# A change to a kernel

A Trainium2 kernel in Tile for eight cores. Each change is traced through the code before it is run; then its result is given, and at the end why.

## The inputs

From the reference program:

~~~python
D_MODEL = 1024
BATCH = 1
SEQ = 2048
DEPTH = 1
GRID_W = 64
CTX_LEN = 256
EXPAND = 2
D_MIX = EXPAND * D_MODEL
D_A = D_MIX // 2
D_B = D_MIX - D_A
HA_HEADS = 8
HA_DK = 128
HA_DV = D_A // HA_HEADS
A_QK = HA_HEADS * HA_DK
HB_HEADS = 8
HB_DK = 128
HB_DV = D_B // HB_HEADS
B_QK = HB_HEADS * HB_DK
CONV_K = 3
CONV_CH = 2 * B_QK + D_B
CHUNK = 64
NORM_EPS = 1e-6
COL_SIZES = (A_QK, A_QK, A_QK, D_A, D_A, B_QK, B_QK, D_B, D_B, 2 * HB_HEADS, 2 * HB_HEADS)
N_IN = 3 * A_QK + 2 * D_A + 2 * B_QK + 2 * D_B + 4 * HB_HEADS
kernel_name = "hybrid_hgrn2_gdn_flow_block"
_drawn_inputs = setup_float32
def setup_float32(seed: int = 0) -> dict:
    key = jax.random.key(0)
    ks = jax.random.split(key, 16)
    f32 = jnp.float32
    nrm = lambda k, shape, s: s * jax.random.normal(k, shape, f32)
    x = nrm(ks[0], (BATCH, SEQ, D_MODEL), 1.0)
    c = nrm(ks[1], (BATCH, D_MODEL), 1.0)
    ctx = nrm(ks[2], (BATCH, CTX_LEN, D_MODEL), 1.0)
    c_ctx = nrm(ks[3], (D_MODEL,), 1.0)
    norm_w = 1.0 + nrm(ks[4], (DEPTH, D_MODEL), 0.02)
    ada_w = nrm(ks[5], (DEPTH, D_MODEL, 3 * D_MODEL), 0.5 * D_MODEL ** -0.5)
    ada_b = nrm(ks[6], (DEPTH, 3 * D_MODEL), 0.01)
    w_in = nrm(ks[7], (DEPTH, D_MODEL, N_IN), D_MODEL ** -0.5)
    conv_w = nrm(ks[8], (DEPTH, CONV_K, CONV_K, CONV_CH), 1.0 / CONV_K)
    hg_lb_logits = nrm(ks[9], (DEPTH + 1, 2, A_QK), 0.5)
    gdn_a_log = jnp.log(jax.random.uniform(ks[10], (DEPTH, 2, HB_HEADS), f32, 1.0, 16.0))
    dt = jnp.exp(jax.random.uniform(ks[11], (DEPTH, 2, HB_HEADS), f32, math.log(1e-3), math.log(1e-1)))
    gdn_dt_bias = dt + jnp.log(-jnp.expm1(-dt))
    ha_norm_w = 1.0 + nrm(ks[12], (DEPTH, HA_HEADS, HA_DV), 0.02)
    hb_norm_w = 1.0 + nrm(ks[13], (DEPTH, HB_HEADS, HB_DV), 0.02)
    w_out = nrm(ks[14], (DEPTH, D_MIX, D_MODEL), D_MIX ** -0.5)
    final_norm_w = 1.0 + nrm(ks[15], (D_MODEL,), 0.02)
    return {"x": x, "c": c, "ctx": ctx, "c_ctx": c_ctx, "norm_w": norm_w, "ada_w": ada_w,
            "ada_b": ada_b, "w_in": w_in, "conv_w": conv_w, "hg_lb_logits": hg_lb_logits,
            "gdn_a_log": gdn_a_log, "gdn_dt_bias": gdn_dt_bias, "ha_norm_w": ha_norm_w,
            "hb_norm_w": hb_norm_w, "w_out": w_out, "final_norm_w": final_norm_w}
def setup_float32(seed=0):
    import zlib
    import numpy as np
    out = dict(_drawn_inputs(seed))
    spreads = {}
    factors = {'ctx': 8.0,
     'c_ctx': 8.0,
     'norm_w': 8.0,
     'ada_b': 7.03,
     'hg_lb_logits': 8.0,
     'ha_norm_w': 8.0,
     'hb_norm_w': 8.0,
     'final_norm_w': 2.864}
    for name, (base, spread) in spreads.items():
        noise = np.random.default_rng([zlib.crc32(name.encode()), seed]).standard_normal(out[name].shape)
        drawn = base * np.exp(spread * noise) if base else spread * noise
        out[name] = jnp.asarray(drawn.astype(out[name].dtype))
    for name, factor in factors.items():
        out[name] = (out[name] * factor).astype(out[name].dtype)
    return out
def setup_inputs():
    return {k: jnp.asarray(v).astype(jnp.bfloat16) for k, v in setup_float32(0).items()}
~~~

## The kernel

This version passes the check below. Parts that the changes do not touch are left out, as marked.

~~~python
import numpy as np
import ml_dtypes
from concourse import mybir, bass
from concourse.kernels.custom_comms.mesh import tile_mesh_allgather_device, tile_mesh_alltoall_device
from concourse.kernels.custom_comms.operand import DstId, remote_transfer
from concourse.libnrt import PhysicalAddress, get_dma_mask_from_physical, logical_to_physical_core_id
F32 = mybir.dt.float32
BF = mybir.dt.bfloat16
ALU = mybir.AluOpType
ACTF = mybir.ActivationFunctionType
AX = mybir.AxisListType
EPS = 1e-6
GROUPS = [list(range(8))]
def input_shard_spec():
    return {"ada_w": (None, None, ("core_a", "core_b", "hbm"))}
def _consts():
    i = np.arange(128)
# ... lines 18 to 20 left out
    gt = (i[:, None] > i[None, :])
    lt = (i[:, None] < i[None, :])
    full = []
    full += [eye, le, ge, gt, lt]
    ones = np.ones((128, 128), bool)
    full += [ones, 2 * eye]
    full = np.stack(full, 1).astype(np.float32)
    s = (i % 32)[:, None]
    t = np.arange(32)[None, :]
    comp = []
    for l in (0, 1, 2, 4, 8, 16):
        if l == 0:
            m = (s == t)
            comp.append(np.stack([m, m], 1))
        else:
            f = ((s // l) % 2 == 0) & (t // l == s // l + 1)
            b = ((t // l) % 2 == 0) & (s // l == t // l + 1)
            comp.append(np.stack([f, b], 1))
    comp = np.stack(comp, 1).astype(np.float32)
    blk = ((i // 32)[:, None, None] == np.arange(4)[None, :, None]) & np.ones((1, 1, 32), bool)
    blk = blk.reshape(128, 128).astype(np.float32)
    return np.concatenate([full.reshape(128, -1), comp.reshape(128, -1), blk], 1).astype(ml_dtypes.bfloat16)
def bc(ap, axis, shape):
    return ap.unsqueeze(axis).broadcast_to(shape)
def kernel(tc, ins, outs):
# ... lines 46 to 51 left out
    def pool(name, **kw):
        p = tc.tile_pool(name=name, **kw)
        ctxpools.append(p)
        return p.__enter__()
    def closepool():
        ctxpools.pop().__exit__(None, None, None)
    class _Clock:
# ... lines 59 to 62 left out
        def op(self, e, cost):
            st = max(self.eng.get(e, 0.0), self.cur if self.last not in (None, e) else self.base)
            if self.last == e:
                st = max(st, self.base)
# ... lines 67 to 71 left out
    clk.base = 0.0
# ... lines 73 to 77 left out
    class _Eng:
        def __init__(self, e, key, fix, rate):
            self._e, self._k, self._f, self._r = e, key, fix, rate
        def __getattr__(self, nm):
            fn = getattr(self._e, nm)
            def call(*a, **kw):
# ... lines 84 to 86 left out
                if kw.get("func") in (ACTF.Tanh, ACTF.Exp, ACTF.Ln):
                    lookups.append(x.ins)
# ... lines 89 to 91 left out
        def matmul(self, out, l, r, **kw):
            c = _n(out) / 2300.0
            if l.dtype == F32:
                c *= 4
            clk.op("pe", max(c, 0.03))
            return nc.tensor.matmul(out, l, r, **kw)
# ... lines 98 to 100 left out
    V = _Eng(nc.vector, "dve", 0.1, 1 / 960.0)
    S = _Eng(nc.scalar, "act", 0.2, 1 / 1200.0)
    G = _Eng(nc.gpsimd, "pool", 0.1, 1.9 / 1200.0)
    T = _PE()
    posted = {}
    PACE = 0.6
    lookups = []
    class Stream:
        def __init__(self, gen, prio, ahead=0):
            self.gen, self.prio, self.ready, self.done, self.wait = gen, prio, 0.0, False, ()
            self.ahead = ahead
    def post(*keys):
        for k in keys:
            posted[k] = max(clk.cur, clk.base)
    def run(streams, until=None):
        now = clk.eng.get("pe", 0.0)
        while True:
# ... lines 118 to 132 left out
            clk.base = max(x.ready, 0.0)
            clk.cur, clk.last = clk.base, None
# ... lines 135 to 147 left out
            elif isinstance(r, tuple):
# ... lines 149 to 154 left out
    pers = pool("pers", bufs=1)
# ... lines 156 to 159 left out
    ps, pj, ch, hgp, cvp = _pst("ps", 2), _pst("pj", 2), _pst("ch", 2), _pst("hgp", 1), _pst("cvp", 1)
    cst = pers.tile([128, NCST], BF, name="cst")
    rowa = pers.tile([19, 128], BF, name="rowa")
    nc.scalar.dma_start(out=rowa[0:8, :], in_=ins["c"][0].rearrange("(k p) -> k p", p=128))
    nc.sync.dma_start(out=rowa[8:16, :], in_=ins["c_ctx"][:].rearrange("(k p) -> k p", p=128))
    nc.sync.dma_start(out=cst[:], in_=cst_d[:, :])
    nc.scalar.dma_start(out=rowa[16:19, :], in_=ins["ada_b"][0].rearrange("(k p) -> k p", p=128)[bass.ds(pid * 3, 3), :])
    C = lambda k: cst[:, k * 128:(k + 1) * 128]
    I_BF = C(0)
    ONES = C(5)
# ... lines 170 to 173 left out
    epsc = pers.tile([128, 2], F32, name="epsc")
    V.memset(epsc[:, 0:1], 4 * EPS)
    V.memset(epsc[:, 1:2], 65536 * EPS)
    mh = pers.tile([128, 4], F32, name="mh")
    G.memset(mh[:], -0.5)
# ... lines 179 to 181 left out
    pA = pool("pA", bufs=1)
    drp = pool("drp", bufs=1, space=bass.MemoryType.DRAM)
    diag = pA.tile([128, 27, 128], BF, name="diag")
    adaw = diag[:, 0:24, :].rearrange("p (k a) n -> p k (a n)", k=8)
    nc.scalar.preload_act_table_set("exp_and_others")
    nc.scalar.dma_start(out=adaw, in_=ins["ada_w"][0].rearrange("(k p) n -> p k n", p=128))
    rows = pers.tile([41, 128], BF, name="rows")
    cw = ins["conv_w"][0].rearrange("i j c -> (i j) c")
    for b in range(3):
        nc.scalar.dma_start(out=rows[b * 9:(b + 1) * 9, :], in_=cw[:, bass.ds(pid * 128 + b * 1024, 128)])
    nc.sync.dma_start(out=rows[27:31, :], in_=ins["hg_lb_logits"][:, :, :].rearrange("l d c -> (l d) c")[:, bass.ds(pid * 128, 128)])
    nc.scalar.dma_start(out=rows[31:32, :], in_=ins["ha_norm_w"][0][bass.ds(pid, 1), :])
    nc.scalar.dma_start(out=rows[32:33, :], in_=ins["hb_norm_w"][0][bass.ds(pid, 1), :])
    nc.sync.dma_start(out=rows[33:41, :], in_=ins["norm_w"][0].rearrange("(k p) -> k p", p=128))
    W = pW.tile([128, 8, 8 * 128], BF, name="W", tag="W")
    Wtm = pA.tile([128, 8, 132], BF, name="Wtm")
    wab = pA.tile([128, 8, 32], BF, name="wab")
    w3 = ins["w_in"][0].rearrange("(k p) n -> p k n", p=128)
    WB = {"f0": 1, "f1": 2, "bk": 6, "bv": 7, "bq": 5, "q": 0, "za": 4, "zb": 8}
    wpos = {nm: n for n, nm in enumerate(WB)}
    groups = [(0, 2)] + [(2 + 4 * q, 4) for q in range(4)]
    xf = ins["x"][0]
    cf = ins["ctx"][0]
    XS = {}
    xlat = xf.rearrange("(t p) d -> p t d", p=128)
    def load_x(key, dma):
        xt = pA.tile([128, 1024], BF, name="xt", tag="xt", bufs=3)
# ... lines 209 to 219 left out
    cols = pers.tile([128, 60], F32, name="cols")
    pt = ps([128, 60], BF)
    T.transpose(pt[:, 0:19], rowa[:], I_BF[0:19, 0:19])
    V.tensor_copy(out=cols[:, 41:60], in_=pt[:, 0:19])
    sc_t = pers.tile([128, 16], F32, name="sc_t")
    S.activation(out=sc_t[:], in_=cols[:, 41:57], func=ACTF.Tanh, scale=0.5)
    sc_bf = pers.tile([128, 16], BF, name="sc_bf")
    V.scalar_tensor_tensor(out=sc_t[:], in0=sc_t[:], scalar=1.0, in1=cols[:, 41:57], op0=ALU.add, op1=ALU.mult)
    V.tensor_scalar(out=sc_bf[:], in0=sc_t[:], scalar1=0.5, scalar2=None, op0=ALU.mult)
    mine = pers.tile([128, 6], F32, name="mine")
    pm = ps([128, 6])
    for blk in range(3):
        for k in range(8):
            T.matmul(pm[:, blk * 2:blk * 2 + 2], adaw[:, k, blk * 128:(blk + 1) * 128],
                     sc_bf[:].rearrange("p (w k) -> p k w", w=2)[:, k, :], start=(k == 0), stop=(k == 7))
    mine_i = V.tensor_tensor(out=mine[:].rearrange("p (b w) -> p b w", w=2), in0=pm[:].rearrange("p (b w) -> p b w", w=2),
                    in1=bc(cols[:, 57:60], 2, [128, 3, 2]), op=ALU.add)
    every = pers.tile([128, 8, 6], F32, name="every")
    tile_mesh_allgather_device(tc, every[:], mine[:], "R p f -> S p R f", replica_groups=GROUPS)
    SYNC = mybir.DependencyInfo(mybir.DependencyClass.Sync, mybir.DependencyReason.DATA)
    late = []
    def dma_late(**kw):
        x = nc.sync.dma_start(**kw)
        tc.add_manual_dep(x.ins, mine_i.ins.name, SYNC, reason="after the gathered modulation is sent")
        late.append(x)
# ... lines 245 to 249 left out
    for nm in ("bq", "q", "za", "zb"):
        load_w(nm, dma_late)
    ab_c = pers.tile([128, 4], BF, name="ab_c")
    for d in range(2):
        nc.scalar.dma_start(out=ab_c[:, d:d + 1], in_=ins["gdn_a_log"][0][d:d + 1, bass.ds(pid, 1)].broadcast_to([128, 1]))
        nc.scalar.dma_start(out=ab_c[:, 2 + d:3 + d], in_=ins["gdn_dt_bias"][0][d:d + 1, bass.ds(pid, 1)].broadcast_to([128, 1]))
    pt2 = ps([128, 60], BF)
    T.transpose(pt2[:, 0:41], rows[:], I_BF[0:41, 0:41])
    V.tensor_copy(out=cols[:, 0:41], in_=pt2[:, 0:41])
    mod = every[:].rearrange("p r (b w) -> p (r b) w", w=2)
    sc1 = pers.tile([128, 8, 2], F32, name="sc1")
    V.tensor_scalar(out=sc1[:], in0=mod[:, 8:16, :], scalar1=1.0, scalar2=None, op0=ALU.add)
    V.tensor_tensor(out=sc1[:], in0=sc1[:], in1=bc(cols[:, 33:41], 2, [128, 8, 2]), op=ALU.mult)
    gtc = pers.tile([128, 8], F32, name="gtc")
    V.tensor_copy(out=gtc[:], in_=mod[:, 16:24, 0])
    c1 = pers.tile([128, 2], F32, name="c1")
    V.tensor_tensor(out=c1[:], in0=cols[:, 27:29], in1=cols[:, 29:31], op=ALU.subtract)
    S.activation(out=c1[:], in_=c1[:], func=ACTF.Tanh, scale=0.5)
    c1n = pers.tile([128, 2], F32, name="c1n")
    V.tensor_scalar(out=c1n[:], in0=c1[:], scalar1=0.25, scalar2=-0.25, op0=ALU.mult, op1=ALU.add)
    V.tensor_scalar(out=c1[:], in0=c1[:], scalar1=-0.25, scalar2=0.25, op0=ALU.mult, op1=ALU.add)
    V.tensor_copy(out=Wtm[:, :, 128:132], in_=wab[:].rearrange("p k (j h) -> p k j h", h=8)[:, :, :, bass.ds(pid, 1)].rearrange("p k j o -> p k (j o)"))
    za = pers.tile([128, 2048], BF, name="za")
    zb = pers.tile([128, 2048], BF, name="zb")
    qP = [pers.tile([128, 2048], BF, name=f"qp{d}") for d in range(2)]
    kT = [pers.tile([128, 18, 128], BF, name=f"ktr{d}") for d in range(2)]
    tot = [pers.tile([128, 18], F32, name=f"tot{d}") for d in range(2)]
    PA = pers.tile([128, 16, 128], BF, name="PA")
    va = pers.tile([128, 18, 128], BF, name="va")
    vb = pers.tile([128, 18, 128], BF, name="vb")
    qb = pers.tile([128, 2048], BF, name="qb")
    kb = pers.tile([128, 2304], BF, name="kb")
    qde = pers.tile([128, 2, 2048], BF, name="qde")
    kd = pers.tile([128, 2, 18, 128], BF, name="kd")
    PG = [pers.tile([128, 16, 128], BF, name=f"pg{d}") for d in range(2)]
    PARTS = [list(range(6 * i, 6 * i + 6)) for i in range(3)]
    XT = pers.tile([128, 18, 2, 128], BF, name="XT")
    WN = pers.tile([128, 2, 18, 128], BF, name="WN")
# ... lines 288 to 290 left out
        return pers.tile([128, 2, n], F32, name=nm)
    ab = pers.tile([128, 18, 4], F32, name="ab")
    beta, g, eb, nb, ed, dl, al, aab, br, br2, red = (col(x) for x in ("beta", "g", "eb", "nb", "ed", "dl", "al", "aab", "br", "br2", "red"))
    gs = pers.tile([128, 2, 2, 18], BF, name="gs")
# ... lines 295 to 299 left out
    V.tensor_scalar(out=c1f[:], in0=c1[:], scalar1=-1.0, scalar2=1.0, op0=ALU.mult, op1=ALU.add)
    V.tensor_copy(out=abf[:], in_=ab_c[:])
    S.activation(out=na[:], in_=abf[:, 0:2], func=ACTF.Exp)
    negi = pers.tile([128, 128], BF, name="negi")
    V.tensor_scalar(out=negi[:], in0=I_BF, scalar1=-1e30, scalar2=None, op0=ALU.mult)
    V.memset(XT[:], 0.0)
    imgs = {}
    for nm in ("bk", "bv", "bq"):
        im = pA.tile([128, 34, 66], BF, name="im" + nm)
        G.memset(im[:], 0.0)
        imc = None
        if nm != "bq":
            imc = pA.tile([128, 258], BF, name="imc" + nm)
            G.memset(imc[:], 0.0)
        imgs[nm] = (im, imc)
    for t in range(27):
        V.tensor_scalar(out=diag[:, t, :], in0=I_BF, scalar1=cols[:, t:t + 1], scalar2=None, op0=ALU.mult)
    HT = {}
    def norm_tiles(keys, hT, w):
        n = len(keys)
        xs = [XS[k] for k in keys]
        ss = pA.tile([128, 4], F32, name="ss", tag="ss", bufs=2)
        for j in range(n):
            S.activation(out=hT[:, 8 * j // n:8 * j // n + 8 // n, :].rearrange("p a b -> p (a b)"), in_=xs[j][:], func=ACTF.Square, accum_out=ss[:, j:j + 1])
        yield None
        rr = pA.tile([128, 4], F32, name="rr", tag="rr", bufs=2)
        V.tensor_scalar(out=ss[:, 0:n], in0=ss[:, 0:n], scalar1=1024 * EPS, scalar2=None, op0=ALU.add)
        G.tensor_tensor(out=rr[:, 0:n], in0=ss[:, 0:n], in1=mh[:, 0:n], op=ALU.pow)
# ... lines 328 to 331 left out
        for k in range(8):
            p = pj([128, n * 128], BF)
            for j in range(n):
                T.transpose(p[:, j * 128:(j + 1) * 128], xs[j][:, k * 128:(k + 1) * 128], I_BF)
            dst = hT[:, k, :]
            if k % 2 == 0:
                S.activation(out=dst, in_=p[:], func=ACTF.Identity, bias=mod[:, k, w:w + 1], scale=sc1[:, k, w:w + 1])
# ... lines 339 to 341 left out
    def gather_h(stg, gis):
        hb = pW.tile([128, 8, 8, 128], BF, name="hb", tag="hb", bufs=1)
        tile_mesh_allgather_device(tc, hb[:].rearrange("p r k t -> p r (k t)"), stg[:].rearrange("p k t -> p (k t)"), "R p f -> S p R f", replica_groups=GROUPS)
        for gi in gis:
            HT[gi] = hb
    def g_x():
        stg = pA.tile([128, 8, 128], BF, name="stg", tag="stg", bufs=1)
        yield from norm_tiles([2], stg, 0)
        gather_h(stg, (1, 2))
        hT = pA.tile([128, 8, 256], BF, name="hT", tag="hT", bufs=1)
        HT[0] = hT
        yield from norm_tiles([0, 1], hT, 1)
        post(("x", 0))
        yield 3.0
        post(("x", 1), ("x", 2))
        load_x(3, dma_late)
        stg = pA.tile([128, 8, 128], BF, name="stg", tag="stg", bufs=1)
        yield from norm_tiles([3], stg, 0)
        yield (("pd", 2),)
        gather_h(stg, (3, 4))
        yield 8.0
        post(("x", 3), ("x", 4))
# ... lines 364 to 372 left out
    def proj(nm, gi):
# ... lines 374 to 376 left out
        for k in range(8):
            o = p[:] if gi == 0 else p[:].rearrange("p (s t) -> p s t", s=4)
            T.matmul(o, W[:, k, n * 128:(n + 1) * 128], hslice(gi, k), start=(k == 0), stop=(k == 7))
        return p
    def silu2(dst, p, n):
        sl = pA.tile([128, 512], F32, name="sl", tag="sl", bufs=2)
        S.activation(out=sl[:, 0:n], in_=p, func=ACTF.Tanh, scale=0.5)
        V.scalar_tensor_tensor(out=dst, in0=sl[:, 0:n], scalar=1.0, in1=p, op0=ALU.add, op1=ALU.mult)
    FA, KA, QA = {}, {}, {}
    def g_proj():
        for gi in range(5):
# ... lines 388 to 390 left out
            for nm in ("bk", "bv", "bq"):
# ... lines 392 to 395 left out
                if gi == 0:
                    S.copy(out=imc[:, 1:257], in_=p[:])
                else:
# ... lines 399 to 401 left out
                    S.copy(out=dst, in_=src)
                yield PACE
            post(("im", gi))
            for j0 in range(0, nt, 2):
                p = pj([128, 2, 132])
                for j in range(2):
                    for k in range(8):
                        T.matmul(p[:, j, :], htile(gi, j0 + j, k), Wtm[:, k, :], start=(k == 0), stop=(k == 7))
                i0 = t0 + j0
                S.copy(out=va[:, i0:i0 + 2, :], in_=p[:, :, 0:128])
                V.tensor_copy(out=ab[:, i0:i0 + 2, :], in_=p[:, :, 128:132])
                yield PACE
            post(("tm", gi))
            if gi >= 1:
                yield (("h1", gi - 1),)
            if gi >= 2:
                yield (("hg", gi - 2),)
            FA[gi], KA[gi] = [], []
            for d in range(2):
                p = proj(f"f{d}", gi)
                th = pA.tile([128, 512], F32, name=f"th{d}", tag=f"th{d}", bufs=1)
                ka = pA.tile([128, 512], BF, name=f"ka{d}", tag=f"ka{d}", bufs=2)
                S.activation(out=th[:, 0:n], in_=p[:], func=ACTF.Tanh, scale=0.5)
                V.tensor_scalar(out=ka[:, 0:n], in0=th[:, 0:n], scalar1=c1n[:, d:d + 1], scalar2=c1[:, d:d + 1], op0=ALU.mult, op1=ALU.add)
                V.tensor_scalar(out=th[:, 0:n], in0=th[:, 0:n], scalar1=c1[:, d:d + 1], scalar2=c1f[:, d:d + 1], op0=ALU.mult, op1=ALU.add)
                FA[gi].append(th)
                KA[gi].append(ka)
                yield PACE
            if gi:
                p = proj("q", gi)
                qa = pA.tile([128, 512], BF, name="qa", tag="qa", bufs=2)
                silu2(qa[:], p[:], 512)
                QA[gi] = qa
            post(("f", gi))
            yield PACE
            if gi:
                o = (gi - 1) * 512
                for nm, dst in (("za", za), ("zb", zb)):
# ... lines 440 to 442 left out
            post(("pd", gi))
    def conv_raw(nm, base, gi, dst):
        n = groups[gi][1] * 128
        im, imc = imgs[nm]
        p = cvp([128, n])
        if gi == 0:
            for j in range(3):
                T.matmul(p[:], diag[:, base + 3 + j, :], imc[:, j:j + 256], start=(j == 0), stop=(j == 2))
        else:
            r0 = (gi - 1) * 8
            for t in range(9):
                T.matmul(p[:].rearrange("p (r c) -> p r c", c=64), diag[:, base + t, :],
                         im[:, r0 + t // 3:r0 + t // 3 + 8, t % 3:t % 3 + 64], start=(t == 0), stop=(t == 8))
        silu2(dst, p[:], n)
    def g_conv():
        for gi, need in ((0, 0), (1, 2), (2, 3), (3, 4), (4, 4)):
# ... lines 459 to 464 left out
            y2 = pA.tile([128, 512], BF, name="cy2", tag="cy2", bufs=1)
            V.tensor_tensor(out=y2[:, 0:n], in0=kv, in1=kv, op=ALU.mult)
            y = pA.tile([128, 512], BF, name="cy", tag="cy", bufs=1)
            conv_raw("bv", 18, gi, y[:, 0:n])
            yield 0
            p2 = cvp([128, 4])
            for j in range(nt):
                T.matmul(p2[:, j:j + 1], y2[:, j * 128:(j + 1) * 128], ONES[:, 0:1], start=True, stop=True)
            s4 = pA.tile([128, 4], F32, name="s4", tag="s4", bufs=2)
            V.tensor_scalar(out=s4[:, 0:nt], in0=p2[:, 0:nt], scalar1=4 * EPS, scalar2=None, op0=ALU.add)
            G.tensor_tensor(out=rk[:, t0:t0 + nt], in0=s4[:, 0:nt], in1=mh[:, 0:nt], op=ALU.pow)
            V.scalar_tensor_tensor(out=irk[:, t0:t0 + nt], in0=rk[:, t0:t0 + nt], scalar=0.5, in1=s4[:, 0:nt], op0=ALU.mult, op1=ALU.mult)
            yield 0
            if gi:
                conv_raw("bq", 0, gi, qb[:, o - 256:o - 256 + n])
                yield 0
            p = cvp([128, nt, 128], BF)
            for j in range(nt):
                T.transpose(p[:, j, :], y[:, j * 128:(j + 1) * 128], I_BF)
            V.tensor_tensor(out=vb[:, t0:t0 + nt, :], in0=p[:], in1=bc(irk[:, t0:t0 + nt], 2, [128, nt, 128]), op=ALU.mult)
            yield 0
            post(("cv", gi))
    def g_gates(pt_):
        lo, hi = PARTS[pt_][0], PARTS[pt_][-1] + 1
        yield tuple(("tm", q) for q in ((0, 1), (2, 3), (3, 4))[pt_])
        n = hi - lo
        R = slice(lo, hi)
        abT = ab[:, lo:hi, :].rearrange("p i j -> p j i")
        A_, B_ = al[:, :, R], aab[:, :, R]
        S.activation(out=beta[:, :, R], in_=abT[:, 2:4, :], func=ACTF.Tanh, scale=0.5)
        V.tensor_scalar(out=beta[:, :, R], in0=beta[:, :, R], scalar1=0.5, scalar2=0.5, op0=ALU.mult, op1=ALU.add)
        V.tensor_tensor(out=A_, in0=abT[:, 0:2, :], in1=bc(abf[:, 2:4], 2, [128, 2, n]), op=ALU.add)
        V.scalar_tensor_tensor(out=B_, in0=A_, scalar=-1.0, in1=A_, op0=ALU.mult, op1=ALU.max)
        S.activation(out=B_, in_=B_, func=ACTF.Exp, scale=-1.0)
        S.activation(out=B_, in_=B_, func=ACTF.Ln, bias=1.0)
        V.tensor_scalar(out=A_, in0=A_, scalar1=0.0, scalar2=None, op0=ALU.max)
        V.tensor_tensor(out=A_, in0=A_, in1=B_, op=ALU.add)
        V.scalar_tensor_tensor(out=g[:, :, R], in0=A_, scalar=-1.0, in1=bc(na[:], 2, [128, 2, n]), op0=ALU.mult, op1=ALU.mult)
        V.tensor_copy(out=gs[:, 0, :, R], in_=g[:, :, R])
        V.tensor_tensor(out=gs[:, 1, :, R], in0=g[:, :, R], in1=gs[:, 0, :, R], op=ALU.subtract)
        yield None
        for d in range(2):
            cum, aft = (C(1), C(3)) if d == 0 else (C(2), C(4))
            p = ps([128, 3, 6])
            for w, m_ in enumerate((cum, aft, ONES)):
                for e in range(2):
                    T.matmul(p[:, w, 0:n], m_, gs[:, e, d, R], start=(e == 0), stop=(e == 1))
            S.activation(out=eb[:, d, R], in_=p[:, 0, 0:n], func=ACTF.Exp)
            S.activation(out=ed[:, d, R], in_=p[:, 1, 0:n], func=ACTF.Exp)
            S.activation(out=dl[:, d, R], in_=p[:, 2, 0:n], func=ACTF.Exp)
            V.tensor_scalar(out=nb[:, d, R], in0=p[:, 0, 0:n], scalar1=-1.0, scalar2=None, op0=ALU.mult)
        yield None
        post(("gt", pt_))
    def grp(c):
        return 0 if c < 2 else (c - 2) // 4 + 1
    def g_dec():
        for pt_ in range(3):
            H = PARTS[pt_]
            yield (("gt", pt_),)
            for c0 in H[::2]:
                cs = (c0, c0 + 1)
                R = slice(c0, c0 + 2)
                yield tuple({("cv", grp(c)) for c in cs})
# ... lines 528 to 530 left out
                def lograte(masked):
                    p = ps([128, 2, 2, 128])
                    for d in range(2):
                        for s_, c in enumerate(cs):
                            for e in range(2):
                                T.matmul(p[:, d, s_, :], gs[:, e, d, c:c + 1].broadcast_to([128, 128]), C(1 + d), start=(e == 0), stop=(e == 1 and not masked))
                            if masked:
                                T.matmul(p[:, d, s_, :], negi[:], C(3 + d), start=False, stop=True)
                    return p
                if c0 >= 2:
                    o = (c0 - 2) * 128
                    pq = lograte(False)
                    S.activation(out=qde[:, :, o:o + 256], in_=pq[:].rearrange("p d s t -> p d (s t)"), func=ACTF.Exp)
                    G.tensor_tensor(out=qde[:, :, o:o + 256], in0=qde[:, :, o:o + 256], in1=bc(qb[:, o:o + 256], 1, [128, 2, 256]), op=ALU.mult)
                dec = pA.tile([128, 2, 2, 128], BF, name="dec", tag="dec", bufs=2)
                pe = lograte(True)
                for d in range(2):
                    for s_, c in enumerate(cs):
                        S.activation(out=dec[:, d, s_, :], in_=pe[:, d, s_, :], func=ACTF.Exp, bias=nb[:, d, c:c + 1])
                yield None
                for s_, c in enumerate(cs):
                    pk = ps([128, 2, 128])
                    kc = kb[:, c * 128:(c + 1) * 128]
                    T.matmul(pk[:, 0, :], kc, kc, start=True, stop=True)
                    if c >= 2:
                        T.matmul(pk[:, 1, :], kc, qb[:, (c - 2) * 128:(c - 1) * 128], start=True, stop=True)
                    for d in range(2):
                        V.scalar_tensor_tensor(out=kd[:, d, c, :], in0=pk[:, 0, :], scalar=br2[:, d, c:c + 1], in1=dec[:, d, s_, :], op0=ALU.mult, op1=ALU.mult)
                        if c >= 2:
                            V.scalar_tensor_tensor(out=PG[d][:, c - 2, :], in0=pk[:, 1, :], scalar=rk[:, c:c + 1], in1=dec[:, d, s_, :], op0=ALU.mult, op1=ALU.mult)
                G.affine_select(out=kd[:, :, R, :], in_=kd[:, :, R, :], pattern=[[0, 2], [0, 2], [-1, 128]], compare_op=ALU.not_equal, fill=1.0, base=0, channel_multiplier=1)
                yield 0
            yield None
            post(("dec", pt_))
    def g_lanes(pt_):
        H = PARTS[pt_]
        lo, nh = H[0], len(H)
        yield (("dec", pt_),)
        NL = 8 * nh
        dA = drp.tile([128, 2, nh, 128], BF, name=f"dA{pt_}")
        for d in range(2):
            nc.sync.dma_start(out=dA[:, d], in_=kd[:, d, lo:lo + nh, :])
        P = pA.tile([128, 16, 2, 16], BF, name="laneP", tag="laneP", bufs=1)
# ... lines 574 to 577 left out
        M = pA.tile([128, 2, 16, 16], BF, name="laneM", tag="laneM", bufs=1)
        V.tensor_copy(out=M[0:NL, 0, :, :], in_=P[0:NL, :, 0, :].rearrange("p a b -> p b a"))
        V.tensor_copy(out=M[0:NL, 1, :, :], in_=P[0:NL, :, 1, :])
        R = pA.tile([128, 2, 256], F32, name="laneR", tag="laneR", bufs=1)
# ... lines 582 to 584 left out
        for m in range(15):
            n = 15 - m
            tmp = pA.tile([128, 2, 64], F32, name="laneT", tag="laneT", bufs=1)
# ... lines 588 to 592 left out
        O = pA.tile([128, 2, 16, 16], BF, name="laneO", tag="laneO", bufs=1)
        RT4 = R[:].rearrange("p d (a b) -> p d b a", b=16)
        S.copy(out=O[0:NL, 0, :, :], in_=RT4[0:NL, 0, :, :])
        V.tensor_copy(out=O[0:NL, 1, :, :], in_=R4[0:NL, 1, :, :])
# ... lines 597 to 602 left out
        post(("ln", pt_))
    I2b = bc(I2, 1, [128, 4, 128])
    def g_newton(pt_, i):
        c0 = PARTS[pt_][2 * i]
        R = slice(c0, c0 + 2)
# ... lines 608 to 611 left out
        def mm4(lf, rf, alloc=ps):
            p = alloc([128, 4, 128])
            for u, (d, c) in enumerate(U):
                T.matmul(p[:, u, :], lf(u, d, c), rf(u, d, c), start=True, stop=True)
# ... lines 616 to 619 left out
        p = ps([128, 4, 128], BF)
        for u, (d, c) in enumerate(U):
            T.transpose(p[:, u, :], XT[:, c, d, :], I_BF)
        T0 = pA.tile([128, 4, 128], BF, name="Tm", tag=f"Tm{i}", bufs=1)
        S.copy(out=T0[:], in_=p[:])
        tf = loc(T0)
        yield None
        for it in range(3):
            p = mm4(full(kd), tf)
            Y = pA.tile([128, 4, 128], BF, name="Y", tag=f"Y{i}", bufs=1)
# ... lines 630 to 632 left out
            if it < 2:
                pt2 = mm4(xf_, loc(Y))
                Tm = pA.tile([128, 4, 128], BF, name="Tm", tag=f"Tm{i}", bufs=1)
                S.copy(out=Tm[:], in_=pt2[:])
                X = pA.tile([128, 4, 128], BF, name="X", tag=f"X{i}", bufs=1) if it == 0 else None
                xo_ = X[:] if it == 0 else None
                if it == 0:
                    S.copy(out=X[:], in_=px[:])
                    xf_ = loc(X)
                else:
                    S.copy(out=XT[:, R, :, :].rearrange("p s d t -> p d s t"), in_=px[:].rearrange("p (d s) t -> p d s t", d=2))
                    xf_ = lambda u, d, c: XT[:, c, d, :]
                tf = loc(Tm)
            else:
                S.copy(out=XT[:, R, :, :].rearrange("p s d t -> p d s t"), in_=px[:].rearrange("p (d s) t -> p d s t", d=2))
            yield None
        pk = ps([128, 2, 128], BF)
        for s_ in range(2):
            c = c0 + s_
            T.transpose(pk[:, s_, :], kb[:, c * 128:(c + 1) * 128], I_BF)
        kt = pA.tile([128, 2, 128], BF, name="kt", tag="kt", bufs=2)
        S.copy(out=kt[:], in_=pk[:])
        ke = pA.tile([128, 2, 2, 128], BF, name="ke", tag="ke", bufs=1)
        shp = [128, 2, 2, 128]
        ktb = bc(kt[:], 1, shp)
        G.tensor_tensor(out=ke[:], in0=ktb, in1=bc(eb[:, :, R], 3, shp), op=ALU.mult)
        G.tensor_tensor(out=kd[:, :, R, :], in0=ktb, in1=bc(red[:, :, R], 3, shp), op=ALU.mult)
        yield None
        pw = mm4(lambda u, d, c: ke[:, d, c - c0, :], (lambda u, d, c: XT[:, c, d, :]))
        S.activation(out=WN[:, :, R, :], in_=pw[:].rearrange("p (d s) t -> p d s t", d=2), func=ACTF.Copy, scale=-1.0)
        yield None
        post(("nt", c0))
    order = [list(range(18)), [1, 0] + list(range(17, 1, -1))]
    def g_chain_b(d):
        for n in range(18):
            c = order[d][n]
            yield (("nt", c - c % 2),)
            p = ch([128, 128])
            T.matmul(p[:], XT[:, c, d, :], vb[:, c, :], start=True, stop=(n == 0))
            wn = WN[:, d, c, :]
            if n:
                T.matmul(p[:], wn, kd[:, d, order[d][n - 1], :], start=False, stop=True)
            S.activation(out=wn, in_=p[:], func=ACTF.Copy, scale=br[:, d, c:c + 1])
            yield None
            if n < 17:
                p2 = ch([128, 128])
                T.matmul(p2[:], kd[:, d, c, :], wn, start=True, stop=True)
                if n == 0:
                    V.tensor_copy(out=kd[:, d, c, :], in_=p2[:])
                    V.tensor_copy(out=Sg[d][:], in_=p2[:])
                else:
                    V.scalar_tensor_tensor(out=kd[:, d, c, :], in0=Sg[d][:], scalar=dl[:, d, c:c + 1], in1=p2[:], op0=ALU.mult, op1=ALU.add)
                    V.scalar_tensor_tensor(out=Sg[d][:], in0=Sg[d][:], scalar=dl[:, d, c:c + 1], in1=p2[:], op0=ALU.mult, op1=ALU.add)
                yield None
            post(("cb", d, c))
    def g_chain_a(d):
        for n in range(17):
            c = order[d][n]
            yield (("hg", grp(c)),)
            p2 = ch([128, 128])
            T.matmul(p2[:], kT[d][:, c, :], va[:, c, :], start=True, stop=True)
            if n == 0:
                V.tensor_copy(out=Ag[d][:], in_=p2[:])
            else:
                V.scalar_tensor_tensor(out=Ag[d][:], in0=Ag[d][:], scalar=tot[d][:, c:c + 1], in1=p2[:], op0=ALU.mult, op1=ALU.add)
            S.copy(out=kT[d][:, c, :], in_=Ag[d][:])
            yield None
            post(("ca", d, c))
    def g_hgrn():
        for gi in range(5):
# ... lines 703 to 709 left out
            if lat:
                qa = QA[gi]
                pv = PA[:, t0 - 2:t0 + 2, :]
                qv_ = [qP[d][:, oq:oq + n] for d in range(2)]
                acc = pA.tile([128, 6, 2, 4, 32], BF, name="acc", tag="acc", bufs=1)
            def compact(li, qs):
                p = hgp([128, 2, 4, 32])
                for d in range(2):
                    for j in range(4):
                        for i in range(4):
                            sl = slice(j * 128 + i * 32, j * 128 + i * 32 + 32)
                            T.matmul(p[32 * i:32 * i + 32, d, j, :], ka[d][:, sl], qs[d][:, sl], start=True, stop=True, tile_position=(0, 32 * i))
                V.tensor_tensor(out=acc[:, li], in0=p[:], in1=bc(COMP[:, li, :, :], 2, [128, 2, 4, 32]), op=ALU.mult)
            if lat:
                compact(0, [qa[:], qa[:]])
                for d in range(2):
                    V.tensor_tensor(out=qv_[d], in0=qa[:], in1=tl[d], op=ALU.mult)
            h = 1
            while h < 128:
                if lat and h <= 16:
                    compact({1: 1, 2: 2, 4: 3, 8: 4, 16: 5}[h], qv_)
                if lat and h == 32:
                    p32 = hgp([128, 4, 32])
                    for j in range(4):
                        for d in range(2):
                            for b in range(2):
                                ob = j * 128 + b * 64
                                so, to = (0, 32) if d == 0 else (32, 0)
                                pp = b * 64 + so
                                T.matmul(p32[pp:pp + 32, j, :], ka[d][:, ob + so:ob + so + 32], qv_[d][:, ob + to:ob + to + 32],
                                         start=True, stop=True, tile_position=(0, pp))
                    for b in range(4):
                        tb = b ^ 1
                        S.copy(out=pv[32 * b:32 * b + 32, :, 32 * tb:32 * tb + 32], in_=p32[32 * b:32 * b + 32, :, :])
                if lat and h == 64:
                    p64 = hgp([128, 4, 64])
                    for j in range(4):
                        for d in range(2):
                            so, to = (0, 64) if d == 0 else (64, 0)
                            T.matmul(p64[so:so + 64, j, :], ka[d][:, j * 128 + so:j * 128 + so + 64],
                                     qv_[d][:, j * 128 + to:j * 128 + to + 64], start=True, stop=True, tile_position=(0, so))
                    for b in range(2):
                        tb = b ^ 1
                        S.copy(out=pv[64 * b:64 * b + 64, :, 64 * tb:64 * tb + 64], in_=p64[64 * b:64 * b + 64, :, :])
                nb_ = n // (2 * h)
                for d in range(2):
                    tv = tl[d].rearrange("p (b two) -> p b two", two=2)
                    kv = ka[d][:, 0:n].rearrange("p (b two h) -> p b two h", two=2, h=h)
                    E, O = tv[:, :, 0:1].broadcast_to([128, nb_, h]), tv[:, :, 1:2].broadcast_to([128, nb_, h])
                    if lat:
                        qv = qv_[d].rearrange("p (b two h) -> p b two h", two=2, h=h)
                        if d == 0:
                            V.tensor_tensor(out=qv[:, :, 1, :], in0=qv[:, :, 1, :], in1=E, op=ALU.mult)
                        else:
                            V.tensor_tensor(out=qv[:, :, 0, :], in0=qv[:, :, 0, :], in1=O, op=ALU.mult)
                    if d == 0:
                        G.tensor_tensor(out=kv[:, :, 0, :], in0=kv[:, :, 0, :], in1=O, op=ALU.mult)
                    else:
                        G.tensor_tensor(out=kv[:, :, 1, :], in0=kv[:, :, 1, :], in1=E, op=ALU.mult)
                    if h == 64:
                        nt_ = tot[d][:, t0:t0 + nt]
                    else:
                        tt = pA.tile([128, 512 // (2 * h)], F32, name=f"tt{d}_{h}", tag=f"tt{d}_{h}", bufs=1)
                        nt_ = tt[:, 0:n // (2 * h)]
                    G.tensor_tensor(out=nt_, in0=tv[:, :, 0], in1=tv[:, :, 1], op=ALU.mult)
                    tl[d] = nt_
                if h == 1:
                    post(("h1", gi))
                h *= 2
                yield None
            for d in range(2):
                p = hgp([128, 4, 128], BF)
                for j in range(nt):
                    T.transpose(p[:, j, :], ka[d][:, j * 128:(j + 1) * 128], I_BF)
                S.copy(out=kT[d][:, t0:t0 + nt, :], in_=p[:, 0:nt, :])
            if lat:
                accv = acc[:].rearrange("p l d j t -> p (l d) (j t)")
                V.tensor_tensor(out=accv[:, 0:6, :], in0=accv[:, 0:6, :], in1=accv[:, 6:12, :], op=ALU.add)
                V.tensor_tensor(out=accv[:, 0:3, :], in0=accv[:, 0:3, :], in1=accv[:, 3:6, :], op=ALU.add)
                V.tensor_tensor(out=accv[:, 0, :], in0=accv[:, 0, :], in1=accv[:, 1, :], op=ALU.add)
                av = accv.rearrange("p l (j t) -> p l j t", j=4)
                for b in range(4):
                    pr = slice(32 * b, 32 * b + 32)
                    V.tensor_tensor(out=pv[pr, :, 32 * b:32 * b + 32], in0=av[pr, 0], in1=av[pr, 2], op=ALU.add)
            yield None
            post(("hg", gi))
    wo = []
    def g_wout():
        yield (("pd", 4),)
        wo3 = ins["w_out"][0].rearrange("(k p) n -> p k n", p=128)
        for m in range(2):
            w = pW.tile([128, 8, 1024], BF, name=f"wo{m}", tag=("W", "hb")[m])
            for k4 in range(2):
# ... lines 803 to 822 stand in the diff
    fnw = pC.tile([128, 1024], BF, name="fnw")
    nc.sync.dma_start(out=fnw[:], in_=ins["final_norm_w"][:].unsqueeze(0).broadcast_to([128, 1024]))
    G.tensor_scalar(out=fnw[:], in0=fnw[:], scalar1=32.0, scalar2=None, op0=ALU.mult)
    gtb = pC.tile([128, 1024], F32, name="gtb")
    def g_gtb():
        for hh in range(2):
            p = cvp([128, 512])
            for k in range(4):
                dg = pC.tile([128, 128], F32, name="dg", tag="dg", bufs=2)
                V.tensor_scalar(out=dg[:], in0=I_BF, scalar1=gtc[:, hh * 4 + k:hh * 4 + k + 1], scalar2=None, op0=ALU.mult)
                T.matmul(p[:, k * 128:(k + 1) * 128], ones32[:, 0:1].broadcast_to([128, 128]), dg[:], start=True, stop=True)
# ... lines 834 to 893 stand in the diff
            for arm in tc.SwitchCoreId([mybir.EngineType.Pool], n=256):
                me = arm.logical % 8
                ph = [logical_to_physical_core_id(arm.logical - me + r, arm.node_id_4 & 1, trn_type="TRN2") for r in range(8)]
                pa = PhysicalAddress.from_phys(ph[0])
                tcc.remote_dma_fused([remote_transfer(
                    dst_ids=[DstId(rid=pa.rid, pnc=pa.pnc)], dma_engine_mask=get_dma_mask_from_physical(ph[me], ph[0]),
                    remote_sem=recv.sem, src=src[:], dst=dst[:, me, :])])
                if me == 0:
                    n = sum(bin(get_dma_mask_from_physical(x, ph[0])).count("1") for x in ph)
                    tcc.wait_inc(recv, n, acquire=[dst[:]])
# ... lines 904 to 925 stand in the diff
                for r in range(8):
                    T.matmul(p[:], Gt[m][:, r, :], wo[m][:, r, sl], start=(r == 0), stop=(r == 7))
                t1 = pC.tile([128, 512], F32, name="t1", tag="t1", bufs=2)
                V.tensor_tensor(out=t1[:], in0=p[:], in1=gtb[:, sl], op=ALU.mult)
                V.tensor_tensor(out=xo[:, sl], in0=t1[:], in1=(xo if m else xown[:, rd])[:, sl], op=ALU.add)
                if m:
                    S.activation(out=ob[:, sl], in_=xo[:, sl], func=ACTF.Square, accum_out=s2[:, hh:hh + 1])
# ... lines 933 to 939 stand in the diff
        if rd == 0:
            yield (("a2a", 1, 0), ("a2a", 1, 1))
        else:
            yield (("of", 0),)
# ... lines 944 to 952 stand in the diff
~~~

## The check

Each version is built for the chip and then run in the instruction-level simulator with its race detector on. The run must end, and the outputs must be finite and agree with the reference within bounds. A version can fail by a data race, a semaphore race, a deadlock, NaN or inf, wrong values, a read of memory that it has not written, or a refusal by the build. The simulator fills memory that was never written with NaN and refuses most reads of bytes that still belong to an earlier tile. Tile gives a tile its slot at its first write; tiles of one tag take their slots in the order in which the code first writes them, while other ready work may be reordered; a deadlock over slots is found when the kernel is built.

## Change 1, to the kernel above

~~~diff
--- before.py
+++ after.py
@@ -803,20 +803,81 @@
                 nc.sync.dma_start(out=w[:, k4 * 4:(k4 + 1) * 4, :], in_=wo3[:, m * 8 + k4 * 4:m * 8 + (k4 + 1) * 4, :])
             wo.append(w)
         yield 0
+    wn2 = pers.tile([128, 2], F32, name="wn2")
+    V.tensor_scalar(out=wn2[:, 0:1], in0=cols[:, 31:32], scalar1=float(0.5 * np.sqrt(128.0)), scalar2=None, op0=ALU.mult)
+    V.tensor_scalar(out=wn2[:, 1:2], in0=cols[:, 32:33], scalar1=float(500.0 / np.sqrt(128.0)), scalar2=None, op0=ALU.mult)
+    hold = {}
+    def prev(d, c):
+        return order[d][order[d].index(c) - 1]
+    NOSYNC = mybir.DependencyInfo(mybir.DependencyClass.NoSync, mybir.DependencyReason.DATA)
+    pre = []
+    def g_pre():
+        yield (("gt", 2), ("dec", 2), ("pd", 4), ("cv", 4), ("hg", 4))
+        pre.append(nc.scalar.preload_act_table_set("natural_log_exp_and_others").ins)
+        for x in lookups:
+            tc.add_manual_dep(pre[0], x.name, NOSYNC, reason="table set order")
+        yield 0
+        post("pre")
+    Gt0 = [pers.tile([128, 8, 128], BF, name=f"Gt0{rd}") for rd in range(2)]
+    def ex(z, rd):
+        b = 1024 if rd == 0 else 0
+        return z[:, b:b + 1024].rearrange("p (s t) -> p s t", s=8)
+    def g_a2a0(rd):
+        yield tuple(("o", q, 0) for q in ((2, 3) if rd == 0 else (0, 1)))
+        tile_mesh_alltoall_device(tc, Gt0[rd][:], ex(za, rd), replica_groups=GROUPS)
+        yield 4.0
+        post(("a2a", rd, 0))
+    def g_out(gi, m):
+        chunks = [2 + gi * 4 + j for j in range(4)]
+        if m == 0:
+            yield ("pre",) + tuple(("ca", d, prev(d, c)) for d in range(2) for c in chunks)
+        else:
+            yield tuple(("cb", d, c) for d in range(2) for c in chunks)
+        p = (ps if m else cvp)([128, 512])
+        for j, c in enumerate(chunks):
+            sl = slice((c - 2) * 128, (c - 1) * 128)
+            po = p[:, j * 128:(j + 1) * 128]
+            if m == 0:
+                T.matmul(po, va[:, c, :], PA[:, c - 2, :], start=True, stop=False)
+                T.matmul(po, kT[0][:, prev(0, c), :], qP[0][:, sl], start=False, stop=False)
+                T.matmul(po, kT[1][:, prev(1, c), :], qP[1][:, sl], start=False, stop=True)
+            else:
+                for d in range(2):
+                    T.matmul(po, WN[:, d, c, :], PG[d][:, c - 2, :], start=(d == 0), stop=False)
+                    T.matmul(po, kd[:, d, prev(d, c), :], qde[:, d, sl], start=False, stop=(d == 1))
+        o2 = hold["pC"].tile([128, 512], BF, name="o2", tag="o2", bufs=2) if m else pA.tile([128, 512], BF, name="o2", tag="cy2", bufs=1)
+        S.activation(out=o2[:], in_=p[:], func=ACTF.Square, scale=(1.0, 7.8125)[m])
+        q2 = None
+        if m == 1:
+            q2 = hold["pC"].tile([128, 512], BF, name="q2", tag="q2", bufs=2)
+            qs = qb[:, gi * 512:(gi + 1) * 512]
+            V.tensor_tensor(out=q2[:], in0=qs, in1=qs, op=ALU.mult)
+        yield None
+        p2 = hgp([128, 512])
+        T.matmul(p2[:], ONES, o2[:], start=True, stop=(m == 0))
+        if m == 1:
+            T.matmul(p2[:], ONES, q2[:], start=False, stop=True)
+        r = hold["pC"].tile([128, 512], F32, name="orr", tag="orr", bufs=2) if m else pA.tile([128, 512], F32, name="orr", tag="th0", bufs=1)
+        x = S.activation(out=r[:], in_=p2[:], func=ACTF.Ln, bias=epsc[:, 1 - m:2 - m])
+        tc.add_manual_dep(x.ins, pre[0].name, NOSYNC, reason="table set order")
+        S.activation(out=r[:], in_=r[:], func=ACTF.Exp, scale=-0.5)
+        zz = (za, zb)[m][:, gi * 512:(gi + 1) * 512]
+        V.tensor_tensor(out=r[:], in0=r[:], in1=zz, op=ALU.mult)
+        V.scalar_tensor_tensor(out=zz, in0=p[:], scalar=wn2[:, m:m + 1], in1=r[:], op0=ALU.mult, op1=ALU.mult)
+        yield None
+        post(("o", gi, m))
     cb = [Stream(g_chain_b(d), 0) for d in range(2)]
     ca = [Stream(g_chain_a(d), 6) for d in range(2)]
     main = [Stream(g_newton(p_, i), 4) for p_ in range(3) for i in range(3)]
     main += [Stream(g_lanes(p_), 0) for p_ in range(3)] + [Stream(g_gates(p_), 1) for p_ in range(3)]
     main += [Stream(g_dec(), 3), Stream(g_x(), 1), Stream(g_hgrn(), 2), Stream(g_conv(), 3), Stream(g_proj(), 0), Stream(g_wout(), 9)]
+    main += [Stream(g_pre(), 4)] + [Stream(g_out(q, 0), 5) for q in (3, 2, 1, 0)] + [Stream(g_a2a0(rd), 5) for rd in range(2)]
     phase = []
     run(cb + main + ca, until=main)
     phase.append(1)
     closepool()
     closepool()
-    pC = pool("pC", bufs=1)
-    wn2 = pers.tile([128, 2], F32, name="wn2")
-    V.tensor_scalar(out=wn2[:, 0:1], in0=cols[:, 31:32], scalar1=float(0.5 * np.sqrt(128.0)), scalar2=None, op0=ALU.mult)
-    V.tensor_scalar(out=wn2[:, 1:2], in0=cols[:, 32:33], scalar1=float(500.0 / np.sqrt(128.0)), scalar2=None, op0=ALU.mult)
+    pC = hold["pC"] = pool("pC", bufs=1)
     xown = pC.tile([128, 2, 1024], BF, name="xown")
     for rd in range(2):
         nc.sync.dma_start(out=xown[:, rd, :], in_=xf.rearrange("(t p) d -> p t d", p=128)[:, bass.ds(pid + (8 if rd == 0 else 0), 1), :])
@@ -834,60 +895,15 @@
             S.copy(out=gtb[:, hh * 512:(hh + 1) * 512], in_=p[:])
             yield 0
         post("gtb")
-    def prev(d, c):
-        return order[d][order[d].index(c) - 1]
-    NOSYNC = mybir.DependencyInfo(mybir.DependencyClass.NoSync, mybir.DependencyReason.DATA)
-    pre = nc.scalar.preload_act_table_set("natural_log_exp_and_others").ins
-    for x in lookups:
-        tc.add_manual_dep(pre, x.name, NOSYNC, reason="table set order")
-    def g_out(gi, m):
-        chunks = [2 + gi * 4 + j for j in range(4)]
-        if m == 0:
-            yield tuple(("ca", d, prev(d, c)) for d in range(2) for c in chunks)
-        else:
-            yield tuple(("cb", d, c) for d in range(2) for c in chunks)
-        p = ps([128, 512])
-        for j, c in enumerate(chunks):
-            sl = slice((c - 2) * 128, (c - 1) * 128)
-            po = p[:, j * 128:(j + 1) * 128]
-            if m == 0:
-                T.matmul(po, va[:, c, :], PA[:, c - 2, :], start=True, stop=False)
-                T.matmul(po, kT[0][:, prev(0, c), :], qP[0][:, sl], start=False, stop=False)
-                T.matmul(po, kT[1][:, prev(1, c), :], qP[1][:, sl], start=False, stop=True)
-            else:
-                for d in range(2):
-                    T.matmul(po, WN[:, d, c, :], PG[d][:, c - 2, :], start=(d == 0), stop=False)
-                    T.matmul(po, kd[:, d, prev(d, c), :], qde[:, d, sl], start=False, stop=(d == 1))
-        o2 = pC.tile([128, 512], BF, name="o2", tag="o2", bufs=2)
-        S.activation(out=o2[:], in_=p[:], func=ACTF.Square, scale=(1.0, 7.8125)[m])
-        q2 = None
-        if m == 1:
-            q2 = pC.tile([128, 512], BF, name="q2", tag="q2", bufs=2)
-            qs = qb[:, gi * 512:(gi + 1) * 512]
-            V.tensor_tensor(out=q2[:], in0=qs, in1=qs, op=ALU.mult)
-        yield None
-        p2 = hgp([128, 512])
-        T.matmul(p2[:], ONES, o2[:], start=True, stop=(m == 0))
-        if m == 1:
-            T.matmul(p2[:], ONES, q2[:], start=False, stop=True)
-        r = pC.tile([128, 512], F32, name="orr", tag="orr", bufs=2)
-        x = S.activation(out=r[:], in_=p2[:], func=ACTF.Ln, bias=epsc[:, 1 - m:2 - m])
-        tc.add_manual_dep(x.ins, pre.name, NOSYNC, reason="table set order")
-        S.activation(out=r[:], in_=r[:], func=ACTF.Exp, scale=-0.5)
-        zz = (za, zb)[m][:, gi * 512:(gi + 1) * 512]
-        V.tensor_tensor(out=r[:], in0=r[:], in1=zz, op=ALU.mult)
-        V.scalar_tensor_tensor(out=zz, in0=p[:], scalar=wn2[:, m:m + 1], in1=r[:], op0=ALU.mult, op1=ALU.mult)
-        yield None
-        post(("o", gi, m))
     o4 = outs[0][0].rearrange("(q r p) d -> p q r d", q=2, r=8)
     of = [pC.tile([128, 8, 1024], BF, name=f"of{rd}") for rd in range(2)]
     for rd in range(2):
         nc.sync.dma_start(out=of[rd][:], in_=xf[rd * 1024:(rd + 1) * 1024, :].rearrange("(r p) d -> p r d", p=128))
     cc = []
+    def open_root():
+        cm = tc.collective(replica_groups=GROUPS, shared_outs=[of[0][:], of[1][:]], sems=2)
+        cc.extend((cm, cm.__enter__()))
     def to_root(rd, src):
-        if not cc:
-            cm = tc.collective(replica_groups=GROUPS, shared_outs=[of[0][:], of[1][:]], sems=2)
-            cc.extend((cm, cm.__enter__()))
         tcc = cc[1]
         recv, dst = tcc.sems[rd], of[rd]
         with tc.spectator_scope("to_root", notify=False):
@@ -904,22 +920,24 @@
         if rd == 1:
             cc[0].__exit__(None, None, None)
     def g_fin(rd):
-        base = 1024 if rd == 0 else 0
         gs = (2, 3) if rd == 0 else (0, 1)
-        Gt = [pC.tile([128, 8, 128], BF, name=f"Gt{m}", tag=f"Gt{m}", bufs=2) for m in range(2)]
+        Gt = [Gt0[rd], pC.tile([128, 8, 128], BF, name="Gt1", tag="Gt1", bufs=2)]
         ob = pC.tile([128, 1024], BF, name="ob", tag="ob", bufs=2)
         s2 = pC.tile([128, 2], F32, name="s2", tag="s2", bufs=2)
         ssf = pC.tile([128, 1], F32, name="ssf", tag="ssf", bufs=2)
         xo = pC.tile([128, 1024], F32, name="xo", tag="xo", bufs=2)
         for m in range(2):
-            yield tuple(("o", q, m) for q in gs)
-            tile_mesh_alltoall_device(tc, Gt[m][:], (za, zb)[m][:, base:base + 1024].rearrange("p (s t) -> p s t", s=8), replica_groups=GROUPS)
-            post(("a2a", rd, m))
-            yield 4.0
             if m == 0:
                 yield ("gtb",)
-            elif rd:
-                yield (("fin", 0),)
+            else:
+                yield tuple(("o", q, m) for q in gs)
+                tile_mesh_alltoall_device(tc, Gt[m][:], ex(zb, rd), replica_groups=GROUPS)
+                if rd:
+                    open_root()
+                post(("a2a", rd, m))
+                yield 4.0
+                if rd:
+                    yield (("fin", 0),)
             for hh in range(2):
                 sl = slice(hh * 512, (hh + 1) * 512)
                 p = (cvp if m == 0 and hh == 0 else pj)([128, 512])
@@ -933,7 +951,8 @@
                 yield 0
         post(("fin", rd))
         V.tensor_scalar(out=ssf[:], in0=s2[:, 0:1], scalar1=s2[:, 1:2], scalar2=1024 * EPS, op0=ALU.add, op1=ALU.add)
-        G.tensor_tensor(out=ssf[:], in0=ssf[:], in1=mh[:, 0:1], op=ALU.pow)
+        S.activation(out=ssf[:], in_=ssf[:], func=ACTF.Ln)
+        S.activation(out=ssf[:], in_=ssf[:], func=ACTF.Exp, scale=-0.5)
         for hh in range(2):
             sl = slice(hh * 512, (hh + 1) * 512)
             V.scalar_tensor_tensor(out=ob[:, sl], in0=xo[:, sl], scalar=ssf[:], in1=fnw[:, sl], op0=ALU.mult, op1=ALU.mult)
@@ -944,9 +963,9 @@
         to_root(rd, ob)
         q = 1 if rd == 0 else 0
         for r4 in range(4):
-            (nc.sync if r4 % 2 else nc.scalar).dma_start(out=o4[:, q, 2 * r4:2 * r4 + 2, :], in_=of[rd][:, 2 * r4:2 * r4 + 2, :])
+            nc.sync.dma_start(out=o4[:, q, 2 * r4:2 * r4 + 2, :], in_=of[rd][:, 2 * r4:2 * r4 + 2, :])
         post(("of", rd))
-    fin = [Stream(g_gtb(), 1)] + [Stream(g_out(q, m), 2) for q in range(4) for m in range(2)] + [Stream(g_fin(rd), 3) for rd in range(2)]
+    fin = [Stream(g_gtb(), 1)] + [Stream(g_out(q, 1), 2) for q in range(4)] + [Stream(g_fin(rd), 3) for rd in range(2)]
     run(cb + ca + fin)
     while ctxpools:
         closepool()
~~~

### Trace

1. The hunks in order.
   - Hunk 1 moves `wn2`, `prev`, `NOSYNC` and `g_out` before the main phase. It adds `g_pre`, two `Gt0` tiles in `pers`, `ex` and `g_a2a0`. For m=0, `g_out` takes PSUM from `cvp`, `o2` from pA tag "cy2" and `r` from pA tag "th0". `main` gains seven streams, and `pC` goes through `hold`.
   - Hunk 2 removes the old copies and splits `open_root` from `to_root`.
   - Hunk 3 makes `Gt[0]` the persistent tile, moves the m=0 all-to-all out of `g_fin`, and opens the root collective after the m=1 all-to-all of rd=1.
   - Hunk 4 replaces the `pow` on `ssf` with Ln and Exp on ScalarE.
   - Hunk 5 issues the output DMAs from sync only and drops the m=0 streams from `fin`.

2. Table order. `g_pre` yields on `("gt", 2), ("dec", 2), ("pd", 4), ("cv", 4), ("hg", 4)`. Tanh, Exp and Ln calls sit in the gates, dec, projection, conv and early setup code; Newton, the lanes and the chains use Copy or `S.copy`. So `lookups` is complete when `pre[0]` is given its edges. The Ln in `g_out` is held behind `pre[0]`, and its Exp reads that Ln's output. The new Ln on `ssf` has no manual edge, but it reads `ssf`, written from `s2`, which comes from `Gt`, hence from a `zz` behind that Ln. The order holds through data.

3. Do tags "cy2" and "th0" still belong to an earlier user? Both have bufs=1. The last conv `y2` is traced before `post(("cv", gi))` for gi=4, and the last `th0` is consumed before `post(("hg", gi))` for gi=4. `g_out` m=0 waits for "pre", posted after both. The shapes match: 512 BF is 1024 B and 512 F32 is 2048 B. Each tag's release therefore depends only on earlier-traced reads.

4. Can `cvp`, with one buffer, deadlock among four m=0 streams? Segment 1 of stream A writes `p` and `o2`; segment 2 writes `p2` (`hgp`, one buffer) and `r`, then reads `p`. With trace order A1, B1, A2, B2, B's first matmul waits on A's last read while A's `p2` matmul is ready and may go first. The tag orders agree: `cvp` A,B; cy2 A,B; `hgp` A,B; th0 A,B. Only A1, B1, B2, A2 would close a cycle. B's segment 1 follows A's on the same modelled engines, so A should be ready first. The selection lines in `run` are left out, so this keeps a small doubt.

5. Waits removed from `g_fin`: the m=0 wait on `("o", q, 0)` moves into `g_a2a0`, which lies in `main` and so is traced before `fin`. The all-to-all writes `Gt0[rd]` before the matmuls read `Gt[0][:, r, :]`, under the same tile name. `ex(za, rd)` gives base 1024 for rd=0, then 0, the same slices as the removed `base`. `g_out` m=0 needs `ca` keys, and `ca` is in the same `run`; `prev` reaches at most position 16, which the 17-trip `g_chain_a` posts.

6. Can `open_root` run before the rd=0 all-to-all for m=1? `to_root` for rd=0 waits for `("a2a", 1, 0), ("a2a", 1, 1)`, the latter posted after `open_root()`, so `cc[1]` exists at first use. rd=1 needs q=0,1 and rd=0 needs q=2,3. Both chains reach their last chunk at n=17, and d=0 is listed first, so rd=0 is likely traced first. Nothing printed forces it: a residual risk, with no stated consequence.

7. Operands. Ln and Exp on `ssf` are [128,1] F32 in SBUF on ScalarE, in the preloaded set. `Gt0` is BF like the removed tile. `hold["pC"]` is filled before any m=1 stream runs. `wn2` reads `cols[:, 31:33]`, written by the copy out of `pt2`. All are legal.

8. Space. `Gt0` is 2 × 8 × 128 × 2 B = 4096 B added to `pers`, live together with `pA`; formerly both `Gt` tiles lived in `pC`, after `pA` closed. The Trainium skill's SBUF page gives about 208 KiB per partition after the descriptor scratch, 212,992 B. The sum follows.

9. `pers`, printed tiles only:
   - za and zb 8192, qP 8192, kT 9216, PA 4096, va and vb 9216, qb 4096, kb 4608, qde 8192, kd 9216, PG 8192, XT 9216, WN 9216: 91,648.
   - `cst` (1408 columns) 2816.
   - small tiles from rowa to c1n 1344; tot 192; ab 288; eleven `col` tiles at 160 are 1760; gs 160; negi 256; wn2 32.
   - Total 98,496. `Sg`, `Ag`, `rk`, `irk`, `c1f`, `abf`, `na` and `ones32` are declared in lines left out and only add.

10. `pW`: W 16,384 and hb 16,384; `wo` reuses their tags. Total 32,768.

11. `pA`:
    - diag 6912, Wtm 2112, wab 512, xt 6144, hT 4096, stg 2048: 21,824.
    - im 13,536, imc 1088, ss and rr 128: 36,576.
    - sl 4096, th 4096, ka 4096, qa 2048: 50,912.
    - cy and cy2 2048, s4 64, dec 2048: 55,072.
    - laneP, M, R, T, O 1024+1024+2048+512+1024: 60,704.
    - Tm, Y, X three of 1024 each 9216, kt 1024, ke 1024, acc 3072: 75,040.
    - tt for h=1..32, 2016 × 2 = 4032: 79,072.

12. Sum before the change: 98,496 + 32,768 + 79,072 = 210,336. The unprinted `Sg` and `Ag` as 512 B F32 tiles are 2048, with some 300 B for the small ones, giving about 212,700. That fits about 208 KiB by a few hundred bytes, consistent with the passing version. After the change the printed tiles alone reach 214,432, over by about 1,500, and about 216,800 with the unprinted ones. Padding to 32 B accounts for less than 1 KiB, so it does not rescue the figure. The reuse of "cy2" and "th0" saves room for `o2` and `r`, but nothing offsets `Gt0`. Because `pers` stays open throughout, these bytes cannot overlap `pA`.

13. Weighing: tags, table order, collective keys and operands close. The trace-order doubts in steps 4 and 6 are schedule dependent. The space excess is met at build on every schedule, provided the usable size is 208 KiB; that figure is approximate, which leaves real room for a pass. The forecast is a build refusal for lack of SBUF.

Verdict before the run: the build refuses it (chance of passing: 45 in 100).

### Result

The version was refused by the build.

~~~text
ValueError: Not enough space for pool "pA" with 77.21875 kb per partition, max_allocated=0 in MemoryType.SB. There was 73.34375 kb per partition left
Pool allocated at kernel.py:65
~~~

## Trying a fix

Step 12 found it: the bytes `Gt0` adds to `pers` have no offset. Pool "pA" asks for 77.21875 kb and 73.34375 kb are left, so 3.875 kb, or 3968 B, are missing; the two `Gt0` tiles take 4096 B.

~~~diff
--- before.py
+++ after.py
@@ -819,5 +819,5 @@
         yield 0
         post("pre")
-    Gt0 = [pers.tile([128, 8, 128], BF, name=f"Gt0{rd}") for rd in range(2)]
+    Gt0 = [PA[:, 8:16, :], PA[:, 0:8, :]]
     def ex(z, rd):
         b = 1024 if rd == 0 else 0
@@ -825,5 +825,5 @@
     def g_a2a0(rd):
         yield tuple(("o", q, 0) for q in ((2, 3) if rd == 0 else (0, 1)))
-        tile_mesh_alltoall_device(tc, Gt0[rd][:], ex(za, rd), replica_groups=GROUPS)
+        tile_mesh_alltoall_device(tc, Gt0[rd], ex(za, rd), replica_groups=GROUPS)
         yield 4.0
         post(("a2a", rd, 0))
~~~

Removing `Gt0` frees 4096 B, leaving 77.34375 kb for a pool of 77.21875 kb, 128 B spare. Each exchange waits for the `g_out` streams that read its half of `PA`: chunks 8 to 15 for rd=0, 0 to 7 for rd=1. New risk: a peer's write into bytes used before must wait for those reads through the ready signal. The order doubts of steps 4 and 6 also remain; a pass is likelier than not. Chance of passing: 72 in 100.

The patched version passed the check.

The run confirms that with `Gt0` inside `PA` the pools fit and the check passes; the patched version was not run on a chip. It cures the fault. It gives up separate buffers: a peer's data must now wait for this core's reads of that half. "chunks 8 to 15" are indices of `PA`; the chunks `c` are 10 to 17, and 2 to 9 for rd=1. The halves of `qP[0]`, read by the same streams, would be another place.

## Why change 1 failed

Pools that are open together share the bytes of a partition, so a tile in `pers` counts against `pA` for its whole life, however late its first write comes. The build's message gives the two sizes that show it: what `pA` asks for and what the pools already open leave. Before the change both `Gt` tiles came from `pC`, which is opened only after the two `closepool()` calls, so they never met `pA`; that placement protected these lines.

On a chip. The build refuses this version, so no program exists and nothing reaches a chip.

The trace in hindsight. The forecast was right, by the true cause. Steps 8 to 12 decided it, and they hold in substance; step 11's 79,072 B for `pA` is exactly what the build asked for. Step 12 put the overrun near 3,800 B, against 3,968 B in the message, and the slack before the change at a few hundred bytes, where it was 128 B. The tiles in lines left out (`Sg`, `Ag` and others) and the width of `col` were estimates, and the "approximate" 208 KiB held well enough. The refusal settles the space question only. The trace-order doubts of steps 4 and 6 concern code that the patched version keeps, and that version passed.

To carry over. When a tile moves from a pool opened late to one that stays open throughout, add its bytes to every pool alive at the same time: here 4096 B met 128 B of slack.
